# A change to a kernel

A Trainium2 kernel in raw Bass. Each change is traced through the code before it is run; then its result is given, and at the end why.

## The inputs

From the reference program:

~~~python
D_MODEL = 1024
BATCH = 1
SEQ = 1024
DEPTH = 1
CHUNK = 64
N_MEM = 256
EPS = 1e-6
GDN_HEADS = 4
GDN_DK = 128
GDN_DV = 128
CONV_K = 4
DSA_HEADS = 8
DSA_HD = 64
IDX_HEADS = 16
IDX_HD = 64
TOPK_MAX = 256
XA_HEADS = 4
XA_HD = 128
D_FF = ((8 * D_MODEL + 3 * 256 - 1) // (3 * 256)) * 256
GDN_KEY_DIM = GDN_HEADS * GDN_DK
GDN_VAL_DIM = GDN_HEADS * GDN_DV
GDN_CONV_CH = 2 * GDN_KEY_DIM + GDN_VAL_DIM
DSA_DIM = DSA_HEADS * DSA_HD
IDX_Q_DIM = IDX_HEADS * IDX_HD
IN_SPLITS = (GDN_CONV_CH, GDN_VAL_DIM, GDN_HEADS, GDN_HEADS,
             DSA_DIM, DSA_DIM, DSA_DIM, IDX_Q_DIM, IDX_HD, IDX_HEADS)
D_IN = GDN_CONV_CH + GDN_VAL_DIM + 2 * GDN_HEADS + 3 * DSA_DIM + IDX_Q_DIM + IDX_HD + IDX_HEADS
D_MIX = GDN_VAL_DIM + DSA_DIM
XA_DIM = XA_HEADS * XA_HD
kernel_name = "hybrid_gdn_dsa_memxattn_block"
_drawn_inputs = setup_inputs
def setup_inputs(seed: int = 0) -> dict:
    key = jax.random.key(seed)
    ks = jax.random.split(key, 24)
    f32 = jnp.float32
    def dense(k, fan_in, fan_out):
        return jax.random.normal(k, (DEPTH, fan_in, fan_out), f32) * fan_in ** -0.5
    def gain(k, n):
        return 1.0 + 0.02 * jax.random.normal(k, (DEPTH, n), f32)
    x = jax.random.normal(ks[0], (BATCH, SEQ, D_MODEL), f32)
    mem = jax.random.normal(ks[1], (BATCH, N_MEM, D_MODEL), f32)
    dt = jnp.exp(jax.random.uniform(ks[6], (DEPTH, GDN_HEADS), f32, np.log(1e-3), np.log(1e-1)))
    return {
        "x": x,
        "mem": mem,
        "g_mix": gain(ks[2], D_MODEL),
        "w_in": dense(ks[3], D_MODEL, D_IN),
        "conv_w": jax.random.normal(ks[4], (DEPTH, CONV_K, GDN_CONV_CH), f32) * CONV_K ** -0.5,
        "a_log": jnp.log(jax.random.uniform(ks[5], (DEPTH, GDN_HEADS), f32, 1.0, 16.0)),
        "dt_bias": dt + jnp.log(-jnp.expm1(-dt)),
        "g_gdn_out": gain(ks[7], GDN_DV),
        "g_q_dsa": gain(ks[8], DSA_HD),
        "g_k_dsa": gain(ks[9], DSA_HD),
        "w_out": dense(ks[10], D_MIX, D_MODEL),
        "g_xattn": gain(ks[11], D_MODEL),
        "g_mem": gain(ks[12], D_MODEL),
        "w_xq": dense(ks[13], D_MODEL, XA_DIM),
        "w_xkv": dense(ks[14], D_MODEL, 2 * XA_DIM),
        "g_xq": gain(ks[15], XA_HD),
        "g_xk": gain(ks[16], XA_HD),
        "w_xo": dense(ks[17], XA_DIM, D_MODEL),
        "g_ffn": gain(ks[18], D_MODEL),
        "w_gu": dense(ks[19], D_MODEL, 2 * D_FF),
        "w_down": dense(ks[20], D_FF, D_MODEL),
    }
def setup_inputs(seed=0):
    import zlib
    import numpy as np
    out = dict(_drawn_inputs(seed))
    spreads = {}
    factors = {'g_gdn_out': 6.555,
     'g_q_dsa': 8.0,
     'g_k_dsa': 8.0,
     'g_xattn': 8.0,
     'g_mem': 8.0,
     'g_xq': 8.0,
     'g_xk': 8.0,
     'g_ffn': 4.264}
    for name, (base, spread) in spreads.items():
        noise = np.random.default_rng([zlib.crc32(name.encode()), seed]).standard_normal(out[name].shape)
        drawn = base * np.exp(spread * noise) if base else spread * noise
        out[name] = __import__('jax').numpy.asarray(drawn.astype(out[name].dtype))
    for name, factor in factors.items():
        out[name] = (out[name] * factor).astype(out[name].dtype)
    return out
~~~

## The kernel

This version passes the check below. Parts that the changes do not touch are left out, as marked.

~~~python
from contextlib import ExitStack
import concourse.bass as bass
from concourse import mybir
F32 = mybir.dt.float32
F32R = mybir.dt.float32r
I32 = mybir.dt.int32
ALU = mybir.AluOpType
ACT = mybir.ActivationFunctionType
AX = mybir.AxisListType.X
P = 128
SEQ, D, N_MEM = 1024, 1024, 256
CHUNK = 64
KT = D // P
TT = SEQ // P
BANK = 512
HALVES = SEQ // BANK
EPS = 1e-6
GH, GD = 4, 128
SH, SD = 8, 64
IH = 16
TOPK = 256
XH = 4
D_FF = 2816
KB = 1024
BIG = 1e30
TAKEN = -3e38
N_SMALL = 88
C_QKV, C_Z, C_B, C_DQ, C_DK, C_DV, C_IQ, C_IK = 0, 1536, 2048, 2056, 2568, 3080, 3592, 4616
EOFF = [P * t * (t + 1) // 2 for t in range(TT + 1)]
RANKED = [7, 2, 3, 6, 5, 4]
NR = len(RANKED)
BITS = 32
FFG = D_FF // 256
RING = 3
# ... lines 35 to 45 stand in the diff
        ins.then_inc(self.sem, 1)
        return ins
    def wait(self, eng, name, rnd=0):
        eng.wait_ge(self.sem, self.value(name, rnd))
def chunks(n):
    return [(c, min(BANK, n - c)) for c in range(0, n, BANK)]
def build_layer(nc, x, mem, g_mix, w_in, conv_w, a_log, dt_bias, g_gdn_out, g_q_dsa, g_k_dsa, w_out,
                g_xattn, g_mem, w_xq, w_xkv, g_xq, g_xk, w_xo, g_ffn, w_gu, w_down, out):
    ctx = ExitStack()
    with ctx:
        base = (nc.sbuf_base + 63) // 64 * 64
        def at(name, shape, kb, dt=F32):
# ... lines 58 to 65 stand in the diff
        d_dram = nc.dram_tensor("dsa_spill", (12, P, SEQ), F32, kind="Internal").ap()
        cur = [0.0]
        def small(name, cols, dt=F32):
            t = at(name, [P, cols], cur[0], dt)
            cur[0] += (cols * 4 + 31) // 32 * 32 / KB
            return t
        ident = small("ident", P)
        Ublk = small("Ublk", P)
        Mblk = small("Mblk", P)
        Us = small("Us", CHUNK)
        Ms = small("Ms", CHUNK)
        I64 = small("I64", CHUNK)
        Lev = small("Lev", 6 * CHUNK)
        negdist = small("negdist", SEQ)
        gB = small("gB", D)
        half_ones = small("half_ones", 2 * P)
        onesw = small("onesw", 63)
# ... lines 83 to 90 left out
        count = small("count", 8)
# ... lines 92 to 114 left out
        assert cur[0] <= 20, cur[0]
# ... lines 116 to 120 left out
        X = at("X", [P, TT, D], 120)
# ... lines 122 to 134 left out
        kdec, vb, wTt = (blk[:, :, 2 * i * BANK:2 * (i + 1) * BANK] for i in range(3))
# ... lines 136 to 140 left out
        Am = at("Am", [P, BANK], 106)
        gam = at("gam", [P, 2, BANK], 108)
        dM = at("dM", [P, BANK], 112)
        gU = at("gU", [P, BANK], 114)
        S = at("S", [P, 2, BANK], 116)
# ... lines 146 to 199 left out
        assert PER % RING == 0
        ups, pairs, freed = {}, {}, []
        for n in range(N_FF):
            if N_OUT <= n < N_KV or n >= N_XO:
                pairs.setdefault(n - (n - N_OUT) % 2 if n < N_KV else n - (n - N_XO) % 2, len(pairs))
                freed.append(("pair" if n not in pairs else "first", len(pairs)))
# ... lines 206 to 238 left out
        class Norm:
            def __init__(self, tag, X, n, dst, ready, flip=0, last=None):
                self.X, self.n, self.dst, self.ready, self.flip = X, n, dst, ready, flip
                self.last = n if last is None else last
                self.ss, self.sd, self.rs, self.xn, self.tr, self.hi, self.lo = (
                    sem(f"{tag}_{x}") for x in ("ss", "sd", "rs", "xn", "tr", "hi", "lo"))
            def bank(self, t, j):
                return 2 * ((t + self.flip) % 2) + j + (4 if t >= self.last else 0)
        def dst_of(m, part, t, j):
            return m.dst[:, part, 4 * j:4 * j + 4, t * P:(t + 1) * P]
        def blocks(bank):
            return ps[:, bank, :].rearrange("p (k c) -> p k c", c=P)
        def norm_act(act, m, after=None):
            def evac(t):
                for j in range(2):
                    act.wait_ge(m.tr, 2 * t + j + 1)
                    act.activation(dst_of(m, 0, t, j), blocks(m.bank(t, j)), ACT.Copy).then_inc(m.hi, 1)
            for t in range(m.n):
# ... lines 257 to 259 left out
                act.activation(junk[:, t % 2, :], m.X[:, t, :], ACT.Square,
                               accum_out=ss[:, t:t + 1]).then_inc(m.ss, 1)
                act.wait_ge(m.ss, t + 1)
                act.activation(sd[:, t:t + 1], ss[:, t:t + 1], ACT.Sqrt, bias=eps_t[:, 0:1],
# ... lines 264 to 269 left out
        def norm_dve_lo(dve, m, t):
            for j in range(2):
                dve.wait_ge(m.hi, 2 * t + j + 1)
                dve.tensor_tensor(dst_of(m, 1, t, j), blocks(m.bank(t, j)),
                                  dst_of(m, 0, t, j).bitcast(F32), ALU.subtract).then_inc(m.lo, 1)
        def norm_pool_tile(pool, m, t, g_count):
# ... lines 276 to 280 left out
            link("p", pool, p_chain, pool.tensor_tensor(xn[:, t % 2, :], m.X[:, t, :], gB[:, :], ALU.mult))
            pool.wait_ge(m.rs, t + 1)
            pool.wait_ge(m.xn, t)
            pool.tensor_tensor(xn[:, t % 2, :], xn[:, t % 2, :], bc(rs[:, t:t + 1], [P, D]), ALU.mult).then_inc(m.xn, 1)
        def norm_dve_tile(dve, m, t, g_count):
            dve.wait_ge(m.sd, t + 1)
            dve.reciprocal(rs[:, t:t + 1], sd[:, t:t + 1]).then_inc(m.rs, 1)
            if m.last == m.n or t not in POOL_TILES:
# ... lines 289 to 295 left out
                dve.scalar_tensor_tensor(xn[:, t % 2, :], m.X[:, t, :], rs[:, t:t + 1], gB[:, :],
# ... lines 297 to 303 left out
        def norm_pe_tile(pe, m, t):
# ... lines 305 to 307 left out
            for j in range(2):
                for k in range(4):
                    mm = pe.transpose(ps[:, m.bank(t, j), k * P:(k + 1) * P],
# ... lines 311 to 315 left out
        def up_pe(pe, n, src, spans, ncol=P, between=None, second=None):
# ... lines 317 to 320 left out
            for half, (c, w) in enumerate(spans):
# ... lines 322 to 324 left out
                for k in range(KT):
                    hi, lo = (WS[:, n % RING, s, k * ncol:(k + 1) * ncol] for s in (0, 1))
                    pe.matmul(acc, lo, src[:, 0, k, c:c + w], start=(k == 0), stop=False)
                    pe.matmul(acc, hi, src[:, 1, k, c:c + w], start=False, stop=False)
                    mm = pe.matmul(acc, hi, src[:, 0, k, c:c + w], start=False, stop=(k == KT - 1))
# ... lines 330 to 334 left out
        def down_pe(pe, slots, split, blk, lhs, ready, after=None, third=None):
# ... lines 336 to 359 left out
        def down_dve(dve, blk, first=False, after=None):
            for o in range(16):
                t, h = o // 2, o % 2
                dve.wait_ge(down_out, blk + o + 1)
                if first:
# ... lines 365 to 367 left out
                xs = X[:, t, h * BANK:(h + 1) * BANK]
# ... lines 369 to 386 left out
            if slot < 12:
                return range(2 * slot, 2 * slot + 2)
            return range(24 + 40 * (slot - 12) // Z_SLOTS, 24 + 40 * (slot - 11) // Z_SLOTS)
        cols_ev = sem("cols_tr")
        cols_sb = sem("cols_sb")
        norm1 = Norm("n1", X, TT, HS, lambda e, t: e.wait_ge(x_in[t // 2], 16))
        nm_ss, nm_sd, nm_rs, nm_xn, nm_tr, nm_ev = (sem("nm_" + x) for x in ("ss", "sd", "rs", "xn", "tr", "ev"))
        kw_in = [sem("kw_in0"), sem("kw_in1")]
        kv_done, kv_ev = sem("kv_done"), sem("kv_evac")
        gM_in, kv_out, kv_in = sem("gM_in"), sem("kv_stored"), sem("kv_in")
        m_in = sem("mem_in")
        norm2 = Norm("n2", X, TT, HS, lambda e, t: e.wait_ge(down_add, 16 * 3 + 2 * t + 2),
                     last=TT - 2)
        norm3 = Norm("n3", X, TT, HS, lambda e, t: e.wait_ge(down_add, 16 * 5 + 2 * t + 2), last=TT - 2)
        LV = range(1, 6)
        g0p = steps("g0_pe", ["sums"] + [f"st{u}" for u in range(8)] + ["cols"])
# ... lines 403 to 415 stand in the diff
        tp = steps("gpost_pe", [f"tr{i}" for i in range(TT)])
        T_ON = 6
        td = steps("gpost_dve", ["e0", "r0"] + [f"on0{h}" for h in range(2)] + [f"y{i}" for i in range(T_ON)]
                   + ["e1", "r1"] + [f"on1{h}" for h in range(2)] + [f"y{i}" for i in range(T_ON, TT)])
        ta = steps("gpost_act", [f"q{t}" for t in range(T_ON)] + ["sd0"] + [f"q{t}" for t in range(T_ON, TT)] + ["sd1"])
        z_in = sem("z_in")
        qk_in = [sem(f"qk_in{i}") for i in range(3)]
        D_UNITS = [4, 5, 6, 7, 0, 1, 2, 3]
        d0p = steps("d0_pe", [f"st{u}" for u in D_UNITS] + [f"bc{e}" for e in range(16)])
        d0a = steps("d0_act", [f"sq{u}" for u in D_UNITS] + ["sd"])
        d0d = steps("d0_dve", ["rs"] + [f"n{e}" for e in range(16)])
        v_tr, v_ev = sem("v_tr"), sem("v_ev")
        lg, Lw, ex, rcp, nrm = (sem("dsa_" + x) for x in ("lg", "L", "exp", "r", "norm"))
        ptr, pta, ptd, pvd, dyb = (sem("dsa_" + x) for x in ("ptr", "pt_act", "pt_dve", "pv", "y"))
        duos = [(t, a) for q in range(TT // 2) for a in range(SH // 2) for t in (q, TT - 1 - q)]
        pt0 = [0]
        for t, a in duos:
            pt0.append(pt0[-1] + 2 * len(chunks((t + 1) * P)))
        def pt_banks(i):
            t = duos[i][0]
            per = chunks((t + 1) * P)
            return [(pt0[i] + hp * len(per) + k, hp, c, w) for hp in range(2) for k, (c, w) in enumerate(per)]
# ... lines 438 to 447 left out
            return 6 if j < 7 else 2
        hs_hi, hs_lo = sem("hs_hi"), sem("hs_lo")
        YS = [(10, None), (11, 12), (13, 14), (0, 1), (2, 3), (4, 5), (6, 7), (8, 9)]
        def y_part(k, part):
            i = YS[k][part]
            return y0lo[:, :] if i is None else HS[:, i // KT, i % KT, :]
        xkp = steps("xk_pe", ["stat", "v0", "v1", "bc0", "bc1"])
        xka = steps("xk_act", ["sq", "sd", "v0", "v1"])
        xkd = steps("xk_dve", ["rs", "n0", "n1"])
        xu_done, xu_ev, xsq, xst, xsd, xrs = (sem("xq_" + x) for x in ("half", "evac", "sq", "sums", "sd", "rs"))
        xlg, x_max, xmx, xex, xr, xpn, xptr, xpte = (sem("xa_" + x) for x in (
            "lg", "rawmax", "max", "exp", "r", "pn", "ptr", "pt"))
        xov = sem("xa_ov")
        xo_, xohi, xolo = sem("xa_o"), sem("xa_ohi"), sem("xa_olo")
        f_sil, f_prod, f_hi, f_lo = sem("ff_silu"), sem("ff_prod"), sem("ff_hi"), sem("ff_lo")
        f_half = sem("ff_half")
# ... lines 464 to 471 stand in the diff
            return u, (kD if u < 4 else qD)[:, u % 4, half * BANK:(half + 1) * BANK], half
        def bc_bank(e):
            return e % 3 if e < 8 else e % 2
        def gdn_order(prep, tail, new_v=None, from_state=None, to_state=None, out=None, beside=None):
            def run(step, c):
                if step:
# ... lines 478 to 484 stand in the diff
                run(new_v, c)
                if c < 12:
                    b, parts = c // 4 + 1, PREP[4 * (c % 4):4 * (c % 4) + 4]
                    prep(b, parts[0])
                    run(to_state, c)
                    prep(b, parts[1])
                    run(from_state, c)
                    prep(b, parts[2])
                    run(out, c)
                    prep(b, parts[3])
                else:
                    tail(2 * (c - 12))
                    run(to_state, c)
                    run(from_state, c)
                    run(out, c)
                    tail(2 * (c - 12) + 1)
        block = ctx.enter_context(nc.Block())
        @block.sync
        def _(sp):
# ... lines 504 to 523 left out
            for i in range(4):
                sp.dma_start(X[:, 2 * i:2 * i + 2, :], xv[:, 2 * i:2 * i + 2, :]).then_inc(x_in[i], 16)
# ... lines 526 to 544 left out
            xka.wait(sp, "v1")
# ... lines 546 to 554 left out
            gp.wait(sp, "k1", 3)
            sp.dma_start(kD[:, :, :], back[1]).then_inc(qk_in[1], 16)
            gp.wait(sp, "v1", 3)
            sp.dma_start(zS[:, :, :], z_dram.rearrange("u p c -> p u c")).then_inc(z_in, 16)
            gp.wait(sp, "w1", 3)
# ... lines 560 to 564 left out
            for i in (2, 3):
                sp.dma_start(X[:, 2 * i:2 * i + 2, :], xv[:, 2 * i:2 * i + 2, :]).then_inc(x_in[i], 16)
            sp.wait_ge(pvd, len(duos))
            for i in (0, 1):
                sp.dma_start(X[:, 2 * i:2 * i + 2, :], xv[:, 2 * i:2 * i + 2, :]).then_inc(x_in[i], 16)
# ... lines 570 to 588 left out
            for t in range(TT):
                sp.wait_ge(down_add, 16 * (PAIRS_FF + FFG - 1) + 2 * t + 2)
                sp.dma_start(out[0, t * P:(t + 1) * P, :], X[:, t, :]).then_inc(out_sem, 16)
            sp.wait_ge(out_sem, 16 * TT)
        @block.gpsimd
        def _(pool):
# ... lines 595 to 611 left out
            def split(n_split, slot, land, free, cols):
# ... lines 613 to 616 left out
                pool.tensor_tensor(hi, w, bc(zero1[:, 0:1], [P, cols]), ALU.add).then_inc(w_hi, 1)
                pool.wait_ge(w_hi, n_split + 1)
                pool.tensor_tensor(lo, w, hi.bitcast(F32), ALU.subtract).then_inc(w_split, 1)
            def split_of(n):
                free = None
                if n >= RING:
                    kind, count = freed[n - RING]
                    free = {"up": (unit_done, count), "first": (first_done, count), "pair": (down_out, 16 * count)}[kind]
# ... lines 625 to 636 left out
            for r in (0, CHUNK):
                rows = slice(r, r + CHUNK)
                for dst, src in ((Us, Ublk), (Ms, Mblk), (I64, ident)):
                    pool.tensor_copy(dst[rows, :], src[rows, r:r + CHUNK])
# ... lines 641 to 653 left out
                return ap.rearrange("p (u c) -> p u c", c=CHUNK)
            def mask_of(m):
                return bc(m.unsqueeze(1), [P, 8, CHUNK])
            def gates(b):
                if b:
                    gp.wait(pool, "diff", b - 1)
                else:
                    g0d.wait(pool, "bk2")
                    pool.wait_ge(hs_done, 1)
                for dst, by, name in ((gU, gdec, "gU"), (dM, bk2, "dM")):
                    gl.mark(pool.tensor_tensor(v8(dst[:, :]), bc(by[:, 8 * b:8 * b + 8].unsqueeze(2), [P, 8, CHUNK]),
                                               mask_of(Us[:, :]), ALU.mult), name, b)
            def level(b, s):
                gl.mark(pool.tensor_tensor(v8(gam[:, s % 2, :]), v8(Am[:, :]),
                                           mask_of(Lev[:, s * CHUNK:(s + 1) * CHUNK]), ALU.mult), f"X{s}", b)
            def prep(b, part):
# ... lines 670 to 682 stand in the diff
                elif part in ("z1", "z2", "z3"):
                    gp.wait(pool, f"y{part[1]}", b)
                    level(b, int(part[1]) + 2)
                    if b == 0 and part == "z3":
                        split_of(N_OUT + 1)
                elif part == "z5" and b < 3:
                    gates(b + 1)
                elif part == "next" and b < 3:
                    if b < 0:
                        gates(0)
                    ga.wait(pool, "gam", b + 1)
                    gl.wait(pool, "dM", b + 1)
                    gl.mark(pool.tensor_tensor(gam[:, 0, :], gam[:, 0, :], dM[:, :], ALU.mult), "gD", b + 1)
            def decayed(c):
                if c + 1 == SEQ // CHUNK:
                    return
# ... lines 699 to 703 left out
                sl_.mark(pool.tensor_tensor(Sl[:, :].rearrange("p (a l c) -> p a l c", a=2, l=2),
                                            S[:, (c + 1) % 2, :].rearrange("p (a l c) -> p a l c", a=2, l=2),
                                            bc(last.unsqueeze(3), [P, 2, 2, P]), ALU.mult), "Sl", c)
# ... lines 707 to 709 left out
            for i, (t, a) in enumerate(duos):
                for hp in range(2):
# ... lines 712 to 714 left out
                    pool.tensor_tensor(p, p, bc(sm8[:, 16 + j % 8:17 + j % 8], [P, (t + 1) * P]), ALU.mult).then_inc(nrm, 1)
# ... lines 716 to 720 left out
            def ff_round(g, first=False):
                for j in range(PER):
# ... lines 723 to 733 left out
                    if first and j == 0:
                        for t in POOL_TILES:
                            norm_pool_tile(pool, norm3, t, 3)
            ff_round(0, first=True)
# ... lines 738 to 746 left out
        def both(src, hl):
            return QKV[:, src + 2 * hl:src + 2 * hl + 2, :].rearrange("p a t -> p (a t)")
# ... lines 749 to 757 left out
        def _(pe):
# ... lines 759 to 791 left out
            for j in range(2):
                for q in range(4):
                    col = 4 * j + q
                    mm = pe.matmul(ps[:, 6 + j, q * P:(q + 1) * P], bc(rs[:, 64 + col:65 + col], [P, P]), ident[:, :],
                                   start=True, stop=True)
                xkp.mark(mm, f"bc{j}")
            xka.wait(pe, "v1")
# ... lines 799 to 830 left out
            for u in range(2, 12):
                up_pe(pe, N_QKV + u, HS, WHOLE)
                if u == 3:
                    pe.wait_ge(consts, 2)
                    g0d.wait(pe, "g")
                    for i, lhs in enumerate((Ublk[:, :], Mblk[:, :], half_ones[:, 0:P], half_ones[:, P:2 * P])):
# ... lines 837 to 863 left out
            def last_two(k, first, ready=None):
                for i in first:
# ... lines 866 to 868 left out
                    for half, (c, w) in enumerate(WHOLE):
# ... lines 870 to 878 left out
                    elif i == 1 and k >= 3:
                        mm.then_inc(hs_done, 1)
            def beside(part):
                if part == "diff":
# ... lines 883 to 886 left out
                elif part == "x0":
# ... lines 888 to 905 left out
            def prep(b, part):
                B = b % 2
                if part == "next" and b < 3:
                    if b >= 0:
                        ga.wait(pe, "y5", b)
                    gl.wait(pe, "gU", b + 1)
                    gp.mark(pe.matmul(ps[:, 0, :], Mblk[:, :], gU[:, :], start=True, stop=True), "diff", b + 1)
                elif part == "gq":
                    if b:
                        ga.wait(pe, "w1", b - 1)
                    def gq(bank, src):
                        def fn(ul, par, r):
                            c0 = (4 * b + ul // 2) * P + par * CHUNK
                            c = slice(c0, c0 + CHUNK)
                            return pe.matmul(ps[r, bank, ul * CHUNK:(ul + 1) * CHUNK], both(4, ul % 2)[:, c],
                                             both(src, ul % 2)[:, c], start=True, stop=True)
                        return fn
                    per_unit(b, gq(2, 4))
# ... lines 924 to 936 stand in the diff
                                              ident[:, :])
                        gp.mark(mm, f"{part}{j}", b)
                elif part[0] in "yz":
                    s = int(part[1])
                    def tri(bank, lhs, rhs):
                        return per_unit(b, lambda ul, par, r: pe.matmul(
# ... lines 943 to 955 stand in the diff
                            gl.wait(pe, "TT0", b)
                        if s < 5:
                            mm = tri(2, TTm[:, B, :], Ym[:, :])
                        else:
                            mm = tri(1, Ym[:, :], TTm[:, B, :])
                        gp.mark(mm, f"z{s}", b)
                elif part == "w":
                    gd.wait(pe, "TT5", b)
                    for ul in range(8):
                        for par in range(2):
                            r = slice(CHUNK * par, CHUNK * par + CHUNK)
                            c = slice(ul * CHUNK, (ul + 1) * CHUNK)
                            mm = pe.matmul(ps[:, 2 + par, c], nkbd[r, ul * P:(ul + 1) * P], TTm[r, B, c],
                                           start=True, stop=True)
                            if ul == 7:
                                gp.mark(mm, f"w{par}", b)
            def new_v(c):
                b = c // 4
                B = b % 2
                if c % 4 == 0:
                    gd.wait(pe, "TT5", b)
# ... lines 977 to 982 left out
                for ul, hl, hh, r in pairs_of(c):
                    mm = pe.matmul(ps[r, 4, hl * P:(hl + 1) * P], TTm[r, B, ul * CHUNK:(ul + 1) * CHUNK],
                                   vb[r, B, ul * P:(ul + 1) * P], start=(hl == 0), stop=(c == 0 and hl == 1),
                                   skip_group_check=True)
                if c:
                    if c % 4 == 0:
                        ga.wait(pe, "w1", b)
                    sd_.wait(pe, "S", c - 1)
                    for ul, hl, hh, r in pairs_of(c):
                        w0, h = BANK * hh + ul * CHUNK, 2 * hh + hl
                        mm = pe.matmul(ps[r, 4, hl * P:(hl + 1) * P], wTt[:, B, w0:w0 + CHUNK],
                                       S[:, c % 2, h * P:(h + 1) * P], start=False, stop=(hl == 1), skip_group_check=True)
                sp_.mark(mm, "v", c)
            def from_state(c):
                if c:
                    for ul, hl, hh, r in pairs_of(c):
                        w0, h = c * P + CHUNK * hh, 2 * hh + hl
                        mm = pe.matmul(ps[r, 4, 2 * P + hl * P:2 * P + (hl + 1) * P], both(0, hl)[:, w0:w0 + CHUNK],
# ... lines 1001 to 1003 left out
            def to_state(c):
                B = (c // 4) % 2
                sa_.wait(pe, "vn", c)
                for ul, hl, hh, r in pairs_of(c):
                    mm = pe.matmul(ps[:, 6 + hh, hl * P:(hl + 1) * P], kdec[r, B, ul * P:(ul + 1) * P],
                                   vn[r, hl * P:(hl + 1) * P], start=True, stop=True)
                sp_.mark(mm, "s", c)
            def out(c):
                B = (c // 4) % 2
                if c:
                    sd_.wait(pe, "ot", c - 1)
                for ul, hl, hh, r in pairs_of(c):
                    mm = pe.matmul(ps[r, 5, hl * P:(hl + 1) * P], QKm[r, B, ul * CHUNK:(ul + 1) * CHUNK],
# ... lines 1017 to 1019 left out
            def norm_bc(e):
# ... lines 1021 to 1023 left out
                for hp in range(2):
                    mm = pe.matmul(ps[SD * hp:SD * (hp + 1), bc_bank(e), :], bc(pick(g, 2 * j + hp), [32, SD]),
                                   rsH[32 * g:32 * g + 32, :], start=True, stop=True)
                d0p.mark(mm, f"bc{e}")
# ... lines 1028 to 1078 left out
            def logits(i):
# ... lines 1080 to 1083 left out
                for k, (c, w) in enumerate(per):
# ... lines 1085 to 1222 left out
            def ff_round(g, first=False):
                for j in range(4):
                    slot, b0 = (N_FF + j) % RING, 2 * (j % 2)
                    beside, rest = (norm_between(norm3), norm_rest(norm3)) if first and j == 0 else (None, None)
# ... lines 1227 to 1246 left out
            ff_round(0, first=True)
# ... lines 1248 to 1250 left out
        def _(act):
# ... lines 1252 to 1255 left out
            for t in range(2):
                act.activation(junk[:, t, :], M0[:, t, :], ACT.Square, accum_out=ss[:, 64 + t:65 + t]).then_inc(nm_ss, 1)
                act.wait_ge(nm_ss, t + 1)
                act.activation(sd[:, 64 + t:65 + t], ss[:, 64 + t:65 + t], ACT.Sqrt, bias=eps_t[:, 0:1],
# ... lines 1260 to 1285 left out
            xka.mark(act.activation(sd[:, 64:72], ps[:, 6, 0:8], ACT.Sqrt, bias=eps_t[:, 0:1], scale=1.0 / GD), "sd")
# ... lines 1287 to 1289 left out
            def queries(a):
# ... lines 1291 to 1293 left out
                for half, (c, w) in enumerate(SCORED):
# ... lines 1295 to 1303 left out
            for hh in range(2):
                rows = slice(CHUNK * hh, CHUNK * hh + CHUNK)
                w5 = ps[rows, 5, 64:64 + 16 * 8].rearrange("p (c w) -> p c w", w=8)
                for kind in range(2):
                    w0 = 4 * kind + 2 * hh
                    act.activation(by_head(wb2, 32 * kind)[rows], w5[:, :, w0:w0 + 2], ACT.Copy)
# ... lines 1310 to 1323 left out
            def counts(h, beside):
                k, g = h // 2, h % 2
                act.wait_ge(rank_cand, max(1, h))
                for q in range(3 * g, 3 * g + 3):
# ... lines 1328 to 1331 left out
                    act.activation((beside if m % 2 else gB)[:, 0:n], score[:, EOFF[t]:EOFF[t + 1]], ACT.Sign,
                                   bias=cand[:, q:q + 1].bitcast(F32), scale=-1.0,
                                   accum_out=count[:, q:q + 1]).then_inc(rank_count, 1)
# ... lines 1335 to 1339 left out
            for u in range(12):
# ... lines 1341 to 1346 left out
                if u == 1:
# ... lines 1348 to 1353 left out
                    g0a.mark(act.activation(gtmp[:, 32:64], gtmp[:, 32:64], ACT.Ln, bias=1.0), "ln")
# ... lines 1355 to 1361 left out
            def spill(v):
# ... lines 1363 to 1366 left out
                for half in range(HALVES):
                    src = up_bank(n, half) if v < 14 else ps[:, 4 + 2 * (v - 14) + half, :]
                    ins = act.activation(cacc[:, v % 2, half * BANK:(half + 1) * BANK], src, ACT.Silu if v < 4 else ACT.Copy)
# ... lines 1370 to 1372 left out
            for v in range(14):
# ... lines 1374 to 1390 left out
                if v == 12:
# ... lines 1392 to 1394 left out
                    d0a.mark(act.activation(sdH[:, :], ps[:, 7, :], ACT.Sqrt, bias=eps_t[:, 0:1], scale=1.0 / SD), "sd")
# ... lines 1396 to 1402 left out
            def prep(b, part):
                B = b % 2
                if part == "next" and b < 3:
                    gp.wait(act, "diff", b + 1)
                    ga.mark(act.activation(gam[:, 0, :], ps[:, 0, :], ACT.Exp), "gam", b + 1)
                elif part[0] == "y":
                    gp.wait(act, part, b)
                    ga.mark(act.activation(Ym[:, :], ps[:, 0, :], ACT.Copy), part, b)
                elif part == "w":
                    if b >= 2:
                        sp_.wait(act, "o", 4 * (b - 1) - 1)
                    for j in range(2):
                        gp.wait(act, f"w{j}", b)
                        ga.mark(act.activation(wTt[:, B, j * BANK:(j + 1) * BANK], ps[:, 2 + j, :], ACT.Copy),
# ... lines 1417 to 1461 left out
            def exp_of(i, hp):
# ... lines 1463 to 1466 left out
                act.activation(p, p, ACT.Exp, bias=sm8[:, j % 8:j % 8 + 1], scale=-1.0,
# ... lines 1468 to 1480 left out
            def y_hi(k):
                src = yA[:, k, :] if k < 4 else yB[:, k - 4, :]
                if k == 4:
                    act.wait_ge(dyb, len(duos) // 4)
                act.activation(y_part(k, 0), src, ACT.Copy).then_inc(hs_hi, 1)
# ... lines 1486 to 1508 left out
            for j in range(8):
# ... lines 1510 to 1525 left out
                act.activation(sd[:, 32 + 4 * j:36 + 4 * j], ps[:, 7, 4 * j:4 * j + 4], ACT.Sqrt, bias=eps_t[:, 0:1],
# ... lines 1527 to 1532 left out
                for q in range(4):
                    act.activation(Pb[:, p, q * N_MEM:(q + 1) * N_MEM],
                                   ps[:, 2 + q // 2, (q % 2) * N_MEM:(q % 2 + 1) * N_MEM], ACT.Exp,
                                   scale=rs[:, 32 + 4 * j + q:33 + 4 * j + q], bias=sm8[:, 4 * p + q:4 * p + q + 1],
# ... lines 1537 to 1556 left out
        def _(dve):
# ... lines 1558 to 1575 left out
            def queries_lo(a):
                for half, (c0, w) in enumerate(SCORED):
# ... lines 1578 to 1592 left out
            for j in range(2):
                xkp.wait(dve, f"bc{j}")
                xkd.mark(dve.scalar_tensor_tensor(kv0[:, 0, j * BANK:(j + 1) * BANK], kr[:, 2 * j:2 * j + 2, :].rearrange(
                    "p a c -> p (a c)"), gXKQ, ps[:, 6 + j, :], ALU.mult, ALU.mult), f"n{j}")
            for e, (a, j, t, c, w) in enumerate(entries):
# ... lines 1598 to 1613 left out
            for q, t in enumerate(RANKED):
# ... lines 1615 to 1621 left out
            def rank(h):
                k, c = h // 2, slice(3 * (h % 2), 3 * (h % 2) + 3)
                dve.wait_ge(rank_count, 3 * h + 3)
                if k == 0:
                    rlink(dve.tensor_tensor(kth[:, c], count[:, c], limit[:, c], ALU.is_le))
                    rlink(dve.tensor_scalar(thr[:, c], kth[:, c], 1.0, None, ALU.subtract))
                else:
                    rlink(dve.tensor_tensor(keep[:, c], count[:, c], limit[:, c], ALU.is_le))
# ... lines 1630 to 1634 left out
            def above(t):
                q = RANKED.index(t)
                rlink(dve.tensor_scalar(orderW[:, 0:(t + 1) * P], score[:, EOFF[t]:EOFF[t + 1]], kth[:, q:q + 1], 0.0,
                                        ALU.is_gt, ALU.add, accum_out=count[:, q:q + 1]))
# ... lines 1639 to 1643 left out
            def kth_settled():
                rlink(dve.scalar_tensor_tensor(T_up, count[:, 0:NR], float(TOPK), T_up, ALU.is_ge, ALU.mult))
                rlink(dve.tensor_tensor(T_kth, T_kth, T_up, ALU.add))
            def mask(t, stage):
                n, q = (t + 1) * P, RANKED.index(t)
                s = score[:, EOFF[t]:EOFF[t + 1]]
                V, room, tie, order = kth[:, q:q + 1], count[:, q:q + 1], tieW[:, 0:n], orderW[:, 0:n]
                if stage == "count":
                    above(t)
                    rlink(dve.tensor_scalar(room, room, -1.0, float(TOPK), ALU.mult, ALU.add))
                elif stage == "tie":
                    rlink(dve.tensor_scalar(tie, s, V, None, ALU.is_equal))
                elif stage in range(4):
                    c0, c1 = 2 * P * stage, min(2 * P * (stage + 1), n)
                    rlink(dve.tensor_tensor_scan(order[:, c0:c1], bc(ones1[:, 0:1], [P, c1 - c0]), tie[:, c0:c1],
                                                 order[:, c0 - 1:c0] if stage else 0.0, ALU.mult, ALU.add))
                elif stage == "kept":
                    rlink(dve.scalar_tensor_tensor(tie, order, room, tie, ALU.is_le, ALU.mult))
                elif stage == "out":
                    rlink(dve.scalar_tensor_tensor(tie, s, V, tie, ALU.is_le, ALU.subtract))
                else:
# ... lines 1665 to 1672 stand in the diff
                     34: [(5, 2)], 36: [(5, "kept")], 38: [(5, "out"), (5, "bias")], 40: [(6, "count")],
                     42: [(6, "tie")], 44: [(6, 0)], 46: [(6, 1)], 47: [(6, 2), (6, 3)],
# ... lines 1675 to 1691 stand in the diff
                dve.wait_ge(up_freed, ups[N_QKV + u] + 1)
                if u >= 2:
                    dve.wait_ge(silu_ev, u - 1)
                y, r = cacc[:, u % 2, :], raw[:, u % 2, :]
                clink(dve.tensor_scalar(y, r[:, 0:SEQ], tap(u, 0), None, ALU.mult))
                for k in range(1, 4):
                    ins = dve.scalar_tensor_tensor(y, r[:, k:k + SEQ], tap(u, k), y, ALU.mult, ALU.add)
                    if k < 3:
                        clink(ins)
                ins.then_inc(conv_ev, 1)
                if u == 0:
                    g0d.mark(dve.tensor_tensor(by_head(gtmp), by_head(wb2, 32), bc(dtB[:, :].unsqueeze(1), [P, 16, 2]), ALU.add), "z")
                    g0d.wait(dve, "z")
                    g0d.mark(dve.tensor_scalar(gtmp[:, 64:96], gtmp[:, 0:32], 0.0, None, ALU.max), "max")
                    g0d.wait(dve, "max")
                    g0a.wait(dve, "ln")
                    g0d.mark(dve.tensor_tensor(gtmp[:, 64:96], gtmp[:, 64:96], gtmp[:, 32:64], ALU.add), "sp")
                    g0d.wait(dve, "sp")
                    g0a.wait(dve, "ea")
                    g0d.mark(dve.scalar_tensor_tensor(by_head(gdec), by_head(gtmp, 64), -1.0, bc(alB[:, :].unsqueeze(1), [P, 16, 2]),
# ... lines 1712 to 1731 left out
            for v in range(Z_SLOTS):
                if v == 12:
                    columns()
                for h in half_steps(12 + v):
                    rank(h)
            d0a.wait(dve, "sd")
            d0d.mark(dve.reciprocal(rsH[:, :], sdH[:, :]), "rs")
            def v4(t, c0=0):
                return t[:, c0:c0 + 4 * P].rearrange("p (h c) -> p h c", c=P)
            def v8(ap):
                return ap.rearrange("p (u c) -> p u c", c=CHUNK)
            def prep(b, part):
                B = b % 2
                if part == "gq":
                    if b >= 2:
                        sp_.wait(dve, "o", 4 * (b - 1) - 1)
# ... lines 1748 to 1755 stand in the diff
                        sc = slice(8 * b + 4 * tl, 8 * b + 4 * tl + 4)
# ... lines 1757 to 1763 stand in the diff
                    gd.mark(dve.transpose(Tm[:, :], TTm[:, B, :]), "T0", b)
                elif part == "v":
                    if b == 0:
                        g0a.wait(dve, "bk")
# ... lines 1768 to 1774 stand in the diff
                    gp.wait(dve, f"z{s}", b)
                    if s < 5:
                        gd.wait(dve, f"T{s - 1}", b)
                        gd.mark(dve.tensor_tensor(Tm[:, :], Tm[:, :], ps[:, 2, :], ALU.subtract), f"T{s}", b)
                        gd.wait(dve, f"T{s}", b)
                        gd.mark(dve.transpose(TTm[:, B, :], Tm[:, :]), f"TT{s}", b)
                    else:
                        gd.wait(dve, f"TT{s - 1}", b)
                        gd.mark(dve.tensor_tensor(TTm[:, B, :], TTm[:, B, :], ps[:, 1, :], ALU.subtract), f"TT{s}", b)
            def out(c):
                sp_.wait(dve, "o", c)
                o = QKV[:, 0:4, :].rearrange("p (l a) t -> p l (a t)", l=2)[:, :, c * P:(c + 1) * P]
                v = ps[:, 5, 0:2 * P].rearrange("p (l c) -> p l c", c=P)
                if c:
                    qa_.wait(dve, "qs", c - 1)
                    ins = dve.tensor_tensor(o, o, v, ALU.add)
# ... lines 1791 to 1799 left out
                    sd_.mark(dve.tensor_tensor(new, Sl[:, :].rearrange("p (a c) -> p a c", a=2), kv, ALU.add), "S", c)
                else:
                    sd_.mark(dve.tensor_copy(new, kv), "S", c)
# ... lines 1803 to 1810 left out
            def scale_o(i, t0, t1, hl):
                ro = gtmp[:, 32 + 4 * t0:32 + 4 * t1].rearrange("p (c l) -> p c l", l=2)
                o = both(0, hl)[:, 2 * t0 * P:2 * t1 * P].rearrange("p (c k) -> p c k", k=P)
                td.mark(dve.tensor_tensor(o, o, bc(ro[:, :, hl:hl + 1], [P, 2 * (t1 - t0), P]), ALU.mult), f"on{i}{hl}")
# ... lines 1815 to 1819 left out
            def head_norm(e):
                u, src, half = half_unit(e)
                d0p.wait(dve, f"bc{e}")
                d0d.mark(dve.scalar_tensor_tensor(src, src, gK if u < 4 else cols_t[:, 52 + u:53 + u], ps[:, bc_bank(e), :],
# ... lines 1824 to 1840 left out
                    head_norm(6)
                    head_norm(7)
                elif h in (4, 6):
                    if h == 4:
                        dve.wait_ge(qk_in[0], 16)
                        dve.wait_ge(z_in, 16)
                        dve.wait_ge(v_tr, TT)
                    head_norm(2 * h)
                    y_of_tile(3 * (h - 4) // 2)
                else:
                    head_norm(2 * h - 1)
                    y_of_tile(3 * (h - 5) // 2 + 1)
                    head_norm(2 * h)
                    head_norm(2 * h + 1)
                    y_of_tile(3 * (h - 5) // 2 + 2)
            def prep_and_masks(b, part):
# ... lines 1857 to 1863 stand in the diff
                if p in (34, 46):
                    bias_only(p // 46)
                if p == 63:
                    dve.sem_inc(masks_made, 1)
            gdn_order(prep_and_masks, tail, to_state=to_state, out=out)
            mean_o(1, T_ON, TT)
            inverse_o(1, T_ON, TT)
            for hl in range(2):
                scale_o(1, T_ON, TT, hl)
            for t in range(T_ON, TT):
                y_of_tile(t)
            meet(2, dve)
            def logits_of(i, hp):
                t, a = duos[i]
                j, n, h = 2 * i + hp, (t + 1) * P, 2 * a + hp
                dve.wait_ge(lg, j + 1)
# ... lines 1880 to 1898 left out
            def y_lo(k):
                src = yA[:, k, :] if k < 4 else yB[:, k - 4, :]
                dve.wait_ge(hs_hi, k + 1)
                dve.tensor_tensor(y_part(k, 1), src, y_part(k, 0).bitcast(F32), ALU.subtract).then_inc(hs_lo, 1)
# ... lines 1903 to 1926 left out
            for p in range(4):
                down_dve(dve, 16 * p, first=(p == 0), after=y_lo_beside if p == 0 else norm_beside(norm2, 2) if p == 3 else None)
# ... lines 1929 to 1935 left out
            for j in range(8):
# ... lines 1937 to 1957 left out
                dve.tensor_tensor(pv, pv, bc(inv.unsqueeze(2), [P, 4, N_MEM]), ALU.mult).then_inc(xpn, 1)
# ... lines 1959 to 1997 left out
~~~

## The check

Each version is built for the chip and then run in the instruction-level simulator with its race detector on. The run must end, and the outputs must be finite and agree with the reference within bounds. A version can fail by a data race, a semaphore race, a deadlock, NaN or inf, wrong values, a read of memory that it has not written, or a refusal by the build. The simulator fills memory that was never written with NaN and refuses most reads of bytes that still belong to an earlier tile. The race detector takes semaphore waits and drains, with what follows from them, as order. Queue order serves between TensorE's matmuls and transposes, except in the row-tile case below; on another engine it does not order a compute instruction's write after an earlier compute instruction's read, whatever the distance. It also counts as data races, when nothing orders them, two engines on one PSUM bank and 32-partition quadrant, reads included; two matmuls from different row tiles of one tiling mode into one bank and quadrant; and two Pool instructions in which different Q7 cores both read or both write the same 16 partitions, the cores being counted from each operand's start partition. A wait on an engine's compute instruction covers its earlier compute instructions. Most reads of SBUF or PSUM bytes last written under another tensor's name are refused, padding included.

## Change 1, to the kernel above

~~~diff
--- before.py
+++ after.py
@@ -35,11 +35,13 @@
 WHOLE = [(0, BANK), (BANK, BANK)]
 SCORED = [(TOPK, BANK - TOPK), (BANK, BANK)]
 class Steps:
-    def __init__(self, sem, names):
+    def __init__(self, sem, names, first=None):
         self.sem, self.names, self.n = sem, list(names), 0
         self.at = {x: i + 1 for i, x in enumerate(self.names)}
+        self.first = {x: i + 1 for i, x in enumerate(first or self.names)}
+        assert sorted(self.first) == sorted(self.at)
     def value(self, name, rnd=0):
-        return rnd * len(self.names) + self.at[name]
+        return rnd * len(self.names) + self.at[name] if rnd else self.first[name]
     def mark(self, ins, name, rnd=0):
         self.n += 1
         assert self.n == self.value(name, rnd), (name, rnd, self.n)
@@ -58,8 +60,8 @@
             return nc.alloc_sbuf_tensor_at(name, shape, dt, offset=base + int(kb * KB))
         def sem(name):
             return ctx.enter_context(nc.semaphore(name))
-        def steps(name, names):
-            return Steps(sem(name), names)
+        def steps(name, names, first=None):
+            return Steps(sem(name), names, first)
         ps = ctx.enter_context(nc.psum_tensor("ps", [P, 8, BANK], F32))
         z_dram = nc.dram_tensor("z_spill", (GH, P, SEQ), F32, kind="Internal").ap()
         kv_dram = nc.dram_tensor("kv_spill", (P, 2 * 4 * N_MEM), F32, kind="Internal").ap()
@@ -403,13 +405,16 @@
         g0a = steps("g0_act", ["beta", "abs", "exp", "ln", "ea"] + [f"sq{u}" for u in range(8)]
                     + ["rows", "ed", "erem", "last", "bk"])
         g0d = steps("g0_dve", ["z", "max", "sp", "g", "ek", "rk2", "eq", "bk2", "ned", "ked"])
-        gp = steps("gdn_pe", ["diff", "GQ"] + [f"{x}{s}" for s in (1, 2, 3) for x in "yz"]
+        gp = steps("gdn_pe", ["diff", "GQ", "k0", "k1", "v0", "v1"] + [f"{x}{s}" for s in LV for x in "yz"] + ["w0", "w1"],
+                   first=["diff", "GQ"] + [f"{x}{s}" for s in (1, 2, 3) for x in "yz"]
                    + ["k0", "k1", "y4", "z4", "v0", "v1", "y5", "z5", "w0", "w1"])
-        gd = steps("gdn_dve", ["A", "Q", "T0"] + [f"{x}{s}" for s in (1, 2, 3) for x in ("T", "TT")]
+        gd = steps("gdn_dve", ["A", "Q", "nk0", "kd0", "nk1", "kd1", "T0", "vb0", "vb1"]
+                   + [f"{x}{s}" for s in (1, 2, 3, 4) for x in ("T", "TT")] + ["TT5"],
+                   first=["A", "Q", "T0"] + [f"{x}{s}" for s in (1, 2, 3) for x in ("T", "TT")]
                    + ["nk0", "kd0", "nk1", "kd1", "T4", "TT4", "vb0", "vb1", "TT5"])
         hs_done = sem("x_slices_done")
         ga = steps("gdn_act", ["gam"] + [f"y{s}" for s in LV] + ["w0", "w1"])
-        gl = steps("gdn_pool", ["gU", "dM", "gD", "X0", "TT0", "X1"] + [f"X{s}" for s in LV if s > 1])
+        gl = steps("gdn_pool", ["gU", "dM", "gD", "X1", "X0", "TT0"] + [f"X{s}" for s in LV if s > 1])
         sp_, sd_ = steps("scan_pe", ["v", "s", "o"]), steps("scan_dve", ["S", "ot"])
         sa_, sl_ = steps("scan_act", ["vn"]), steps("scan_pool", ["Sl"])
         qs_, qa_ = steps("scan_qs_pe", ["qs"]), steps("scan_qs_act", ["qs"])
@@ -464,8 +469,11 @@
         out_sem = sem("out_stored")
         def bc(ap, shape):
             return ap.to_broadcast(shape)
-        PREP = (["gq", "x0"] + [f"{x}{s}" for s in (1, 2, 3) for x in "yz"]
-                + ["k", "y4", "z4", "v", "y5", "z5", "w", "next"])
+        FIRST = (["gq", "x0"] + [f"{x}{s}" for s in (1, 2, 3) for x in "yz"]
+                 + ["k", "y4", "z4", "v", "y5", "z5", "w", "next"])
+        PREP = ["gq", "k", "x0", "v"] + [f"{x}{s}" for s in LV for x in "yz"] + ["w", "next"]
+        def tok_bank(b, part, j):
+            return (0 if b and part == "k" else 3) if j else 1
         LAST2 = (N_Z + 14, N_Z + 15)
         def half_unit(e):
             u, half = e // 2, e % 2
@@ -478,7 +486,7 @@
                     step(c)
             run(beside, "diff")
             prep(-1, "next")
-            for part in PREP:
+            for part in FIRST:
                 run(beside, part)
                 prep(0, part)
             for c in range(SEQ // CHUNK):
@@ -670,13 +678,13 @@
                 B = b % 2
                 if part == "gq":
                     gd.wait(pool, "A", b)
+                    level(b, 1)
                     if b == 0:
                         pool.wait_ge(hs_done, 4)
                     gl.mark(pool.tensor_tensor(v8(Xm[:, :]), v8(Am[:, :]), mask_of(Lev[:, 0:CHUNK]), ALU.mult), "X0", b)
                 elif part == "x0":
                     gl.wait(pool, "X0", b)
                     gl.mark(pool.tensor_tensor(v8(TTm[:, B, :]), mask_of(I64[:, :]), v8(Xm[:, :]), ALU.subtract), "TT0", b)
-                    level(b, 1)
                 elif part == "y1":
                     gd.wait(pool, "Q", b)
                     level(b, 2)
@@ -924,13 +932,16 @@
                     gp.mark(per_unit(b, gq(3, 0)), "GQ", b)
                 elif part in ("k", "v"):
                     for j in range(2):
-                        bank, src = 1 + 2 * j, 4 if part == "k" else 8
-                        if part == "v":
-                            gd.wait(pe, f"kd{j}", b)
-                        elif j:
-                            gd.wait(pe, "Q", b)
-                        elif b:
-                            gd.wait(pe, "TT5", b - 1)
+                        bank, src = tok_bank(b, part, j), 4 if part == "k" else 8
+                        if b == 0:
+                            gd.wait(pe, f"kd{j}" if part == "v" else "Q", b)
+                        elif part == "k":
+                            if j:
+                                ga.wait(pe, "gam", b)
+                            else:
+                                gd.wait(pe, "TT5", b - 1)
+                        else:
+                            gd.wait(pe, "Q" if j else "kd0", b)
                         for q in range(4):
                             c, hl = 4 * b + 2 * j + q // 2, q % 2
                             mm = pe.transpose(ps[:, bank, q * P:(q + 1) * P], both(src, hl)[:, c * P:(c + 1) * P],
@@ -943,13 +954,13 @@
                             ps[r, bank, ul * CHUNK:(ul + 1) * CHUNK], lhs[r, ul * CHUNK:(ul + 1) * CHUNK],
                             rhs[r, ul * CHUNK:(ul + 1) * CHUNK], start=True, stop=True))
                     if part[0] == "y":
-                        gl.wait(pe, f"X{s}", b)
+                        gl.wait(pe, "TT0" if s == 1 else f"X{s}", b)
                         gd.wait(pe, f"T{s - 1}", b)
                         gp.mark(tri(0, gam[:, s % 2, :], Tm[:, :]), f"y{s}", b)
                     else:
                         ga.wait(pe, f"y{s}", b)
                         if s == 5:
-                            gd.wait(pe, "vb0", b)
+                            gd.wait(pe, "TT4" if b else "vb0", b)
                         elif s > 1:
                             gd.wait(pe, f"TT{s - 1}", b)
                         else:
@@ -1665,8 +1676,8 @@
                     rlink(dve.scalar_tensor_tensor(s, tie, -BIG, negdist[:, (TT - 1 - t) * P:SEQ], ALU.mult, ALU.add))
             def bias_only(t):
                 rlink(dve.tensor_copy(score[:, EOFF[t]:EOFF[t + 1]], negdist[:, (TT - 1 - t) * P:SEQ]))
-            MASKS = {15: [(2, "count"), (2, "tie")], 16: [(2, 0), (2, 1)], 17: [(2, "kept"), (2, "out")],
-                     18: [(2, "bias"), (3, "count")], 19: [(3, "tie"), (3, 0)], 20: [(3, 1)], 21: [(3, "kept")],
+            MASKS = {15: [(2, "count"), (2, "tie")], 16: [(2, 0), (2, 1)], 17: [(2, "kept")], 18: [(2, "out"), (2, "bias")],
+                     19: [(3, "count")], 20: [(3, "tie"), (3, 0)], 21: [(3, 1), (3, "kept")],
                      22: [(3, "out"), (3, "bias")], 23: [(4, "count")], 24: [(4, "tie"), (4, 0)], 25: [(4, 1)],
                      26: [(4, 2), (4, "kept")], 28: [(4, "out"), (4, "bias")],
                      30: [(5, "count"), (5, "tie")], 31: [(5, 0), (5, 1)],
@@ -1675,17 +1686,16 @@
                      50: [(6, "kept"), (6, "out")], 52: [(6, "bias"), (7, "count")], 54: [(7, "tie"), (7, 0)],
                      56: [(7, 1)], 58: [(7, 2)], 60: [(7, 3)], 62: [(7, "kept")], 63: [(7, "out"), (7, "bias")]}
             def threshold(p):
-                if p == 10:
+                if p == 13:
                     dve.wait_ge(unit_done, ups[LAST2[1]] + 1)
                     kth_flushed()
                     above(7)
-                elif p == 11:
+                elif p == 14:
                     for t in (2, 3, 6):
                         above(t)
-                elif p == 13:
+                elif p == 15:
                     above(5)
                     above(4)
-                elif p == 14:
                     kth_settled()
             dve.wait_ge(cols_sb, 1)
             for u in range(12):
@@ -1748,8 +1758,10 @@
                     gp.wait(dve, "GQ", b)
                     gl.wait(dve, "gD", b)
                     if b == 0:
+                        dve.wait_ge(hs_done, 3)
+                    gd.mark(dve.tensor_tensor(Am[:, :], ps[:, 2, :], gam[:, 0, :], ALU.mult), "A", b)
+                    if b == 0:
                         dve.wait_ge(hs_done, 4)
-                    gd.mark(dve.tensor_tensor(Am[:, :], ps[:, 2, :], gam[:, 0, :], ALU.mult), "A", b)
                     gd.mark(dve.tensor_tensor(QKm[:, B, :], ps[:, 3, :], gam[:, 0, :], ALU.mult), "Q", b)
                 elif part == "k":
                     for tl in range(2):
@@ -1757,7 +1769,7 @@
                         gp.wait(dve, f"k{tl}", b)
                         for dst, by, name in ((nkbd[:, tl * BANK:(tl + 1) * BANK], ned, "nk"),
                                               (kdec[:, B, tl * BANK:(tl + 1) * BANK], ked, "kd")):
-                            gd.mark(dve.tensor_tensor(v4(dst), v4(ps[:, 1 + 2 * tl, :]), bc(by[:, sc].unsqueeze(2), [P, 4, P]),
+                            gd.mark(dve.tensor_tensor(v4(dst), v4(ps[:, tok_bank(b, part, tl), :]), bc(by[:, sc].unsqueeze(2), [P, 4, P]),
                                                       ALU.mult), f"{name}{tl}", b)
                 elif part == "x0":
                     gl.wait(dve, "TT0", b)
@@ -1768,7 +1780,7 @@
                     for tl in range(2):
                         sc = slice(8 * b + 4 * tl, 8 * b + 4 * tl + 4)
                         gp.wait(dve, f"v{tl}", b)
-                        gd.mark(dve.tensor_tensor(v4(vb[:, B, tl * BANK:(tl + 1) * BANK]), v4(ps[:, 1 + 2 * tl, :]),
+                        gd.mark(dve.tensor_tensor(v4(vb[:, B, tl * BANK:(tl + 1) * BANK]), v4(ps[:, tok_bank(b, part, tl), :]),
                                                   bc(bk[:, sc].unsqueeze(2), [P, 4, P]), ALU.mult), f"vb{tl}", b)
                 elif part[0] == "z":
                     s = int(part[1])
@@ -1857,7 +1869,7 @@
                 prep(b, part)
                 if b < 0:
                     return
-                p = len(PREP) * b + PREP.index(part)
+                p = len(PREP) * b + (PREP if b else FIRST).index(part)
                 threshold(p)
                 for t, stage in MASKS.get(p, ()):
                     mask(t, stage)
~~~

### Trace

1. The hunks in order.
- `Steps` gains `first`. Round 0 reads `self.first`, later rounds read `self.at`.
- `steps` passes `first` through.
- `gp` and `gd` get a new order for rounds 1 to 3 and keep the old one for round 0. `gl` swaps X1 to before X0 and TT0.
- `FIRST` is the old PREP, and `PREP` becomes gq, k, x0, v, y1..z5, w, next. `tok_bank` puts k1 in bank 0 for b>0.
- `gdn_order` uses FIRST for block 0.
- Pool writes `level(b, 1)` (gam slot 1) in gq, ahead of the hs_done 4 wait.
- PE k and v go through `tok_bank` and get new waits; y1 waits TT0; z5 waits TT4 for b>0.
- MASKS and `threshold` move: 10, 11, 13, 14 become 13, 14, 15.
- DVE: A waits hs_done 3, Q waits 4; k and v read through `tok_bank`; `p` uses FIRST for b=0.

2. Does `value` parse as meant? `return rnd * len(self.names) + self.at[name] if rnd else self.first[name]` is the whole sum if rnd, else first. Both orders hold the same names, by the assert. Round 1 starts at len+1, so the count is continuous.

3. Marks for gp. Round 0 on PE: diff, GQ, y1..z3, k0, k1, y4, z4, v0, v1, y5, z5, w0, w1, 18 marks, equal to `first`. Round 1: diff comes from `next` of block 0, then GQ, k0, k1, (x0 none), v0, v1, y1..z5, w0, w1, again 18. Diff has value 19 and w1 36. Round 3 ends at 72. The assert in `mark` holds.

4. Marks for gd. Round 1: A, Q, nk0, kd0, nk1, kd1, T0, vb0, vb1, T1, TT1, ..., T4, TT4, TT5, which is 9+8+1 = 18. Round 0: 3+6+9 = 18. For gl: gU, dM, gD, X1, X0, TT0, then X2 (in y1), X3 (z1), X4 (z2), X5 (z3). That matches in every round, since part gq now calls `level(b,1)` first.

5. PREP slices. Sixteen parts, four per c. With c=0: gq(1), k(1), x0(1), v(1); c=1: y1, z1, y2, z2; c=2: y3, z3, y4, z4; c=3: y5, z5, w, next. Block 3 ends at c=11, and the tail starts at 12.

6. Bank 0 for b>0. Is k1 written while ACT still reads `diff`? PE executes `ga.wait(pe, "gam", b)`, and gam b is the Exp of bank 0. Older y5 b-1 was read by ACT, awaited before diff. Next writer is y1, which waits `gd.wait(pe, f"T{s - 1}", b)`, that is T0. In rounds 1 to 3 T0 follows nk1 and kd1, so both DVE reads of bank 0 are over. The concern fails.

7. Bank 1 for b>0. k0 waits TT5 of b-1, the DVE read of z5's output. v0 waits kd0 b, after nk0 and kd0 have read k0. z5 waits TT4 b; vb0 and vb1 precede TT4, so bank 1 is free.

8. Bank 3 for b>0. v1 waits Q b, the DVE read of GQ's second half. The w matmuls into bank 3 wait TT5 b, later than vb1. Bank 2 keeps its uses: z1 waits TT0, which follows X0, which follows A, the reader of bank 2. Row tiles: all these successions pass through a reader's semaphore, so no pair of row tiles from different steps overlaps in a bank.

9. Banks in block 0. `tok_bank(0, "k", 1)` is 3 and everything else stays as before. k0 now waits Q 0, which DVE marks in gq, before any k. v waits `kd{j}`, z5 waits vb0.

10. SBUF tiles rewritten earlier. `nkbd` of b is written after k0 b; w of b-1, its reader, precedes k0 b on PE, and a wait on PE covers earlier instructions (the Trainium skill's TensorE page has matmuls complete in program order). `kdec[B]` and `vb[B]` of b were read in block b-2; DVE waits `sp_.wait(dve, "o", 4 * (b - 1) - 1)` in gq for b>=2, after those s and v. For b=1 the half B=1 is new. Tm at T0 b: y5 b-1 read it, before GQ b, which A awaited.

11. gam slot 1. X1 b overwrites X5 b-1, read by y5 b-1. Pool waits A b; DVE waited GQ b, later than y5 on PE. y1 waits TT0, later than X1 and X0 on Pool. X3 rewrites slot 1 after gp y1. X2 goes to slot 0 after Q b, the last reader of the mask gam. Am: A b waits gD b, later than X5 b-1. Xm: X0 b follows A b and so gD b, past TT0 b-1. All ordered. Pool's X1 and X0 start at partition 0, so the same cores serve the same partitions.

12. Block 0 and the shared HS memory. Am sits at 106 to 108 KB, gam at 108 to 112, dM and gU at 112 to 116. HS's address and the k order of `last_two` are in left-out lines. What the printed lines allow: slices are 4 KB, hs_done steps by one per k>=3, gates write dM and gU after hs_done 1, and ACT writes gam slot 0 after diff alone. If HS ends at 120, under X, both gam slots lie in one slice (108 to 112), already released when slot 0 is written; Am is in the next slice down. Counts 1, 2, 3 for slices at 112, 108, 104 then fit A waiting 3, and Q waiting 4 fits the slice below. This is an inference; no printed line contradicts it and none settles it.

13. Can a cycle arise? Slot by slot for c=0: PE new_v, GQ(1), to_state, k(1), from_state, out, v(1). k1 needs gam 1, from the earlier `next`. v0 needs kd0 1, and DVE reaches part k after to_state(0), which PE has issued before k. DVE x0 needs TT0, which Pool makes after A. y1 at c=1 needs T0, earlier. z5 needs TT4, from part z4. In block 0, A and Q wait on counts no higher than before. Every wait points to an earlier slot, or within a slot from producer to consumer. No cycle.

14. Same-engine writes after reads on DVE. T_s overwrites Tm after TT_{s-1} read it: DVE waits z_s, and PE's z_s waited TT_{s-1} for s of 2 to 4. TT5 waits TT4. The new place of v between T0 and T1 touches vb only.

15. SP loads. `gp.wait(sp, "k1", 3)` then kD: GQ 3 and all k transposes precede k1 in round 3. `v1` 3 gates zS: the v transposes are finished. If kD and zS are the k and v thirds of QKV, which is in left-out lines, both are free; no later PE part reads both(4) or both(8). The value is 54+4 = 58 for k1, 60 for v1, reached in order.

16. Thresholds. p=13 counts tile 7, p=14 tiles 2, 3, 6, p=15 tiles 5 and 4, then `kth_settled`; all six columns of count are set. `threshold(p)` precedes the masks, so (2,"count") at 15 overwrites count after settling. Tile 2 (n=384) has scan stages 0 and 1 at 16, kept 17, out and bias 18; tile 3 (n=512): count 19, tie and 0 at 20, 1 and kept at 21, out and bias at 22. Each stage once, in order, through the rlink chain. p takes every value 0 to 63 once.

17. Weighing. The marks match, the banks are handed over by reader semaphores and the selection arithmetic is unchanged. The riskiest printed access is k1 in bank 0, closed by `ga.wait(pe, "gam", b)` before and T0 after. The remaining risk is block 0: Am after hs_done 3 and gam slot 1 before hs_done 4, whose slice order is left out but fits. The forecast is a pass.

Verdict before the run: it passes the check (chance of passing: 86 in 100).

### Result

The version passed the check. It also gave the right result on a Trainium2 chip.

## Why change 1 passed

A near version failed with a data race:

~~~text
RaceCondition: Single-core race (core 0)
READ(blk_108) without proper synchronization with prior op WRITE(blk_108) which is DVE instruction #578, but this READ is only synchronized with DVE instructions through #577.
Prior Instruction I-11853 : DVE StreamTranspose wait:S[gdn_dve]>=34 out=[dt.float32@blk_108_set+7168:[[8192, 128], [1, 512]]] in=[dt.float32@Tm_110_set:[[512, 128], [1, 512]]]  update:S[gdn_dve]++1
[cut]
~~~

From that version to this one:

~~~diff
--- before.py
+++ after.py
@@ -961,5 +961,5 @@
                         ga.wait(pe, f"y{s}", b)
                         if s == 5:
-                            gd.wait(pe, "vb0", b)
+                            gd.wait(pe, "TT4" if b else "vb0", b)
                         elif s > 1:
                             gd.wait(pe, f"TT{s - 1}", b)
~~~

The place most easily broken is the left operand's partner in z5: `mm = tri(1, Ym[:, :], TTm[:, B, :])` reads TTm, which the DVE transpose marked TT4 has just written. In block 0 the `first` order puts vb0 (value 16) after TT4 (15), so a wait on vb0 covers TT4. In blocks 1 to 3 the new order puts vb0 at 8 and TT4 at 17 within the round, because `PREP` now runs v before y1. The vb0 wait then no longer covers TT4. PE's y5 waits `T{s - 1}`, which is T4, one short. The line that holds is `gd.wait(pe, "TT4" if b else "vb0", b)`.

The near version waited vb0 in every block. Its message names a DVE StreamTranspose that waits gdn_dve at 34. That is 18 + 16, T4 of block 1, so the transpose is TT4, value 35. The READ was ordered only through #577, T4, while the write is #578. The message as printed does not name the reader, but the two versions differ only in z5's wait, so the reader is z5 of block 1. The rule, from the message and the check, is that a cross-engine read must be ordered after the write by a wait that covers it; the arithmetic comes from the code. The same wait also keeps z5 off bank 1 until vb0 has read it. The chip run also gave the right result.

The trace in hindsight. The forecast was right, but its reasons only partly reach the critical place. Step 7 cites "z5 waits TT4 b" and uses it solely to free bank 1; step 13 says that z5 needs TT4, but no step states that z5 reads TTm, written by TT4. Step 17 ranks k1 in bank 0 as the riskiest printed access, while the near version broke at TTm. Steps 3 and 4 hold on recount: 18 marks per round for gp and for gd.

Step 12 rested on left-out lines, as it says. Its guess also leaves a gap: it calls the gam slice "already released when slot 0 is written" and assigns that slice count 2, while the printed Pool wait before diff is only `pool.wait_ge(hs_done, 1)`; whether PE has passed count 2 before it marks diff depends on `beside("diff")`, whose lines are left out. The pass settles that block 0's ordering is accepted, not which slice each count frees. Step 15's placement of kD and zS also rested on left-out lines.

To carry over. When the order of marks on a shared semaphore changes for some rounds, check each wait that relied on a later mark to cover an earlier one, and list every operand the waiting instruction reads, not only the PSUM bank it writes.
